# A change to a kernel

A Trainium2 kernel in raw Bass. Each change is traced through the code before it is run; then its result is given, and at the end why.

## The inputs

From the reference program:

~~~python
D_MODEL = 1024
BATCH = 1
SEQ = 256
DEPTH = 4
CHUNK = 64
N_MIXERS = 3
HEAD_DIM = 64
N_HEADS = D_MODEL // HEAD_DIM
D_FF = -(-8 * D_MODEL // (3 * 256)) * 256
RMS_EPS = 1e-6
ROPE_THETA = 10000.0
RW_DECAY_LORA = max(32, int(round(1.8 * D_MODEL ** 0.5 / 32)) * 32)
RW_AAA_LORA = max(32, int(round(1.8 * D_MODEL ** 0.5 / 32)) * 32)
RW_MV_LORA = max(32, int(round(1.3 * D_MODEL ** 0.5 / 32)) * 32)
RW_GATE_LORA = max(32, int(round(0.6 * D_MODEL ** 0.8 / 32)) * 32)
RW_GN_EPS = HEAD_DIM * 1e-5
SB_QBLOCK = 128
DS_TOPK_MAX = 256
DS_IDX_HEADS = 8
DS_IDX_DIM = 64
DS_QBLOCK = CHUNK
DS_IN_WIDTH = 3 * D_MODEL + DS_IDX_HEADS * DS_IDX_DIM + DS_IDX_DIM + DS_IDX_HEADS
N_RWKV = (DEPTH + 2) // 3
N_SB = (DEPTH + 1) // 3
N_DSA = DEPTH // 3
DEPTH_2 = 2
H_NA = 4
H_DIL = 6
H_GQ = 6
H_GKV = 2
NA_W = H_NA * HEAD_DIM
DIL_W = H_DIL * HEAD_DIM
GQ_W = H_GQ * HEAD_DIM
GKV_W = H_GKV * HEAD_DIM
D_MIX = NA_W + DIL_W + GQ_W
GRID_W = 64
NA_KH_MAX = 8
NA_KW = 16
def setup_inputs(seed=0):
    out = dict(first_inputs(seed))
    for name, value in second_inputs(seed + 1).items():
        if name != "x":
            out[name + "_2"] = value
    return out
def setup_inputs(seed=0):
    import zlib
    import numpy as np
    out = dict(_drawn_inputs(seed))
    spreads = {}
    factors = {'norm_ffn': 2.986,
     'rw_w1': 8.0,
     'rw_w2': 8.0,
     'rw_v0': 45.346,
     'rw_v1': 17.867,
     'rw_k_k': 4.075,
     'rw_ln_w': 5.504,
     'ds_q_norm': 8.0,
     'ds_k_norm': 8.0,
     'q_norm_g_2': 4.538,
     'k_norm_g_2': 4.429,
     'out_norm_g_2': 2.856,
     'norm2_g_2': 3.694,
     'conv_b_2': 5.477,
     'rw_v2': 6.867,
     'rpb_2': 3.196}
    for name, (base, spread) in spreads.items():
        noise = np.random.default_rng([zlib.crc32(name.encode()), seed]).standard_normal(out[name].shape)
        drawn = base * np.exp(spread * noise) if base else spread * noise
        out[name] = jnp.asarray(drawn.astype(out[name].dtype))
    for name, factor in factors.items():
        out[name] = (out[name] * factor).astype(out[name].dtype)
    return out
~~~

## The kernel

This version passes the check below. Parts that the changes do not touch are left out, as marked.

~~~python
import numpy as np
import concourse.bass as bass
from concourse import mybir
from contextlib import ExitStack, contextmanager
D, S, P = 1024, 256, 128
KT = D // P
NT = S // P
NH, HD = 16, 64
F_FF = 2816
FT = F_FF // P
CH = 64
N_SEL, IDX_HEADS = 64, 8
# ... lines 13 to 21 left out
UNITS = {"rwkv": 38, "stick": 32, "dsa": 38, "multi": 32, "ffn": 44}
TAB = {}
_at = 0
# ... lines 25 to 32 stand in the diff
VEC = {}
_at = 0
for _n, _w in ([(f"mix_g{i}", KT) for i in range(6)] + [(f"ffn_g{i}", KT) for i in range(6)]
# ... lines 36 to 44 left out
class Steps:
    def __init__(self, eng, sem):
        self.eng, self.sem, self.n, self.off = eng, sem, 0, 0
    def did(self, ins):
        ins.then_inc(self.sem, 1)
        self.n += 1
    def settle(self):
        self.eng.wait_ge(self.sem, self.off + self.n)
    @contextmanager
    def repeat(self, count, per, first=0):
        with self.eng.Fori(first, first + count) as i:
            before, self.off = self.n, i * per - first * per
            yield i
            assert self.n - before == per, (self.n - before, per)
        self.n, self.off = before + count * per, 0
# ... lines 60 to 83 left out
def build_program(nc, layers, x_in, wa, wd, tab_in, vec_in, na_in, out):
# ... lines 85 to 90 left out
    with ctx:
# ... lines 92 to 94 left out
        hT = sb("hT", [P, KT, S])
        sq = sb("sq", [P, KT, S])
        qkv = sb("qkv", [P, 29, S])
        vtok = sb("vtok", [P, NT, D])
        oT = sb("oT", [P, KT, S])
# ... lines 100 to 102 left out
        tab = sb("tab_sb", [P, TAB_W])
        vec = sb("vec_sb", [P, VEC_W])
        planes = sb("planes", [P, 8, KT * S])
# ... lines 106 to 108 left out
        work = sb("work", [P, 8, S])
# ... lines 110 to 112 left out
        def split(name, shape, offset):
            return nc.alloc_sbuf_tensor_at(name, shape, f32r, offset=offset)
# ... lines 115 to 123 left out
        def T(name):
            a, w = TAB[name]
            return tab[:, a:a + w]
# ... lines 127 to 129 left out
                else vec[:, a + k:a + k + 1]
        B = [ctx.enter_context(nc.psum_tensor(f"bank{i}", [P, 512], f32)) for i in range(8)]
        sems = {}
# ... lines 133 to 148 stand in the diff
        s = sems
        N_CONST = 2
        block = ctx.enter_context(nc.Block())
        def zm_(h):
            return planes[:, 0, (h % 4) * 512:(h % 4) * 512 + 384]
        def ln_(h):
            return planes[:, 2, (h % 2) * 512:(h % 2) * 512 + 384]
        def lg_(h):
            return planes[:, 2, 1024 + (h % 2) * 512:1024 + (h % 2) * 512 + 384]
        def plane(j):
            return planes[:, j, :].rearrange("p (k t) -> p k t", k=KT)
        def norm_bank(m):
            return B[2] if m and plan[m - 1]["kind"] != "ffn" else B[6]
        CC = NT
        kk_, em, kb, bb, gate, bonus = plane(0), plane(3), plane(4), plane(5), plane(6), plane(7)
        kq = planes[:, 1:3, :].rearrange("p a (k c q t) -> p (a k) c q t", k=KT // 2, c=CC, q=2)
        sc = [qkv[:, 8 * c:8 * c + 8, :].rearrange("p a b -> p (a b)").rearrange("p (i n) -> p i n", i=4)
# ... lines 166 to 183 stand in the diff
                pe.wait_ge(s["xm_ready"], 48 * r + 8 * (j + 1))
                project(L, 8 * j, 8, x_split[j])
            def loaded(n):
                pe.wait_ge(a_loaded[(u + n) % 4], 16 * ((u + n) // 4 + 1))
                return ring_a[:, (u + n) % 4, :]
            def low(n, dst, m):
                pe.wait_ge(s["w_lo"], L["us"] + n + 1)
                return product(dst[:, 0:S], w_split[:, (u + n) % 4, :, :], x_split[m])
# ... lines 192 to 198 left out
            pe.wait_ge(s["proj_evac"], L["proj"] + 24)
# ... lines 200 to 216 left out
            for n in range(KT):
# ... lines 218 to 220 left out
                mm(B[n % 4][:, 0:S], T("head_ones"), sq[:, n, :], start=True, stop=True).then_inc(s["kk_sum"], 1)
            for n in range(KT):
                pe.wait_ge(s["rk_ready"], 8 * r + n + 1)
                if n >= 4:
                    pe.wait_ge(s["bonus_ready"], 8 * r + n - 3)
                mm(B[4 + n % 4][:, 0:S], T("head_ones"), hT[:, n, :], start=True, stop=True)\
                    .then_inc(s["rk_sum"], 1)
            pe.wait_ge(s["v_final"], 8 * r + 8)
# ... lines 229 to 231 left out
            pe.wait_ge(s["bonus_ready"], 8 * r + 8)
            for g in range(4):
                if g >= 2:
                    pe.wait_ge(s["kt_ready"], 4 * r + g - 1)
                src = kb if g < 2 else bb
                for i in range(4):
                    last = nc.tensor.transpose(B[2 + g % 2][:, i * P:(i + 1) * P], src[:, 4 * (g % 2) + i, 0:P],
                                               T("ident"))
# ... lines 240 to 328 stand in the diff
                    if n >= 2:
                        pe.wait_ge(s["gn_c"], 8 * r + n - 1)
                    mm(B[n % 2][:, 0:S], T("head_mean"), oT[:, n, :], start=True, stop=True)\
                        .then_inc(s["gn_mu"], 1)
                if n >= 2:
                    m = n - 2
                    pe.wait_ge(s["gn_sq"], 8 * r + m + 1)
                    if m >= 2:
                        pe.wait_ge(s["gn_std"], 8 * r + m - 1)
                    mm(B[2 + m % 2][:, 0:S], T("head_mean"), sq[:, m, :], start=True, stop=True)\
                        .then_inc(s["gn_var"], 1)
            out_proj(L, 30, rw_o_split, skipped=3)
        def rwkv_act(act, L, A, evac, xm_hi, out_split):
# ... lines 342 to 353 left out
            A(work[32:64, 6, :], B[2][32:64, 0:S], ACT.Copy).then_inc(s["lora1_ready"], 1)
            for n in range(KT):
# ... lines 356 to 361 left out
                A(gate[:, n, :], B[p][:, 0:S], ACT.Copy).then_inc(s["lora2_ready"], 1)
            for n in range(KT):
                act.wait_ge(s["kk_raw"], 8 * r + n + 1)
                A(sq[:, n, :], kk_[:, n, :], ACT.Square).then_inc(s["kk_sq"], 1)
            for n in range(KT):
# ... lines 367 to 370 left out
                act.wait_ge(s["mid_ready"], r + 1)
# ... lines 372 to 374 left out
                for c in range(CC):
                    cs = slice(c * P, (c + 1) * P)
                    A(dec[:, n, c, 1:P + 1], oT[:, n, cs], ACT.Exp, scale=-KAPPA,
                      bias=small[:, 2 * n + c:2 * n + c + 1])
                    last = A(em[:, n, cs], oT[:, n, cs], ACT.Exp, scale=KAPPA,
                             bias=small[:, 16 + 2 * n + c:17 + 2 * n + c])
                last.then_inc(s["dec_ready"], 1)
            for g in range(4):
# ... lines 383 to 424 stand in the diff
                    A(sq[:, n, :], oT[:, n, :], ACT.Square).then_inc(s["gn_sq"], 1)
                if n >= 1:
                    m = n - 1
                    act.wait_ge(s["gn_var"], 8 * r + m + 1)
                    if m >= 2:
                        act.wait_ge(s["gn_ready"], 8 * r + m - 1)
                    A(work[:, m % 2, :], B[2 + m % 2][:, 0:S], ACT.Sqrt, bias=T("gn_eps")).then_inc(s["gn_std"], 1)
            out_split(L, 30, rw_o_split, lambda n: act.wait_ge(s["gn_ready"], 8 * r + n + 1))
        def p_of(n):
            return n % 2
        def rwkv_dve(dve, L, v, step, lo, tokens_v, out_split, add_out):
# ... lines 436 to 441 left out
            def mixed(group, i, j):
# ... lines 443 to 447 left out
                v.scalar_tensor_tensor(out=work[:, j, :], in0=sq[:, k, :] if num else sq[:, ds(k, 1), :],
                                       scalar=vec[:, a + k:a + k + 1] if num else vec[:, ds(k + a, 1)],
                                       in1=hT[:, k, :] if num else hT[:, ds(k, 1), :],
                                       op0=ALU.mult, op1=ALU.add).then_inc(s["xm_raw"], 1)
# ... lines 452 to 474 left out
            dve.wait_ge(s["proj_evac"], L["proj"] + 24)
            for n in range(KT):
                K, R, Vt, t = qkv[:, 8 + n, :], qkv[:, n, :], qkv[:, 16 + n, :], work[:, n % 2, :]
                dve.wait_ge(s["lora2_ready"], 8 * r + n + 1)
                if j == 0:
                    v.tensor_copy(v_first[:, n, :], Vt).then_inc(s["v_final"], 1)
                else:
# ... lines 482 to 485 left out
                    v.tensor_tensor(Vt, Vt, work[:, 7, :], ALU.add).then_inc(s["v_final"], 1)
                v.tensor_scalar(kk_[:, n, :], K, V(f"k_k_{j}", n), None, ALU.mult).then_inc(s["kk_raw"], 1)
                step.did(v.tensor_scalar(t, bb[:, n, :], 1.0, V(f"k_a_{j}", n), ALU.subtract, ALU.mult))
                dve.wait_ge(s["kk_raw"], 8 * r + n + 1)
                step.settle()
                step.did(v.scalar_tensor_tensor(out=K, in0=t, scalar=1.0, in1=K, op0=ALU.add, op1=ALU.mult))
                step.did(v.tensor_tensor_scan(oT[:, n, :], T("scan_keep"), kb[:, n, :], 0.0, ALU.mult, ALU.add))
# ... lines 493 to 495 left out
                dve.wait_ge(s["v_final"], 8 * r + n + 1)
            mids = oT[:, :, :].rearrange("p k (c t) -> p (k c) t", c=CC)[:, :, P // 2 - 1:P // 2]
            step.did(v.tensor_scalar(small[:, 0:16].unsqueeze(2), mids, KAPPA, None, ALU.mult))
            v.tensor_scalar(small[:, 16:32].unsqueeze(2), mids, -KAPPA, None, ALU.mult).then_inc(s["mid_ready"], 1)
            for n in range(KT):
# ... lines 501 to 515 left out
                step.settle()
                v.tensor_tensor(bb[:, n, :], bb[:, n, :], em[:, n, :], ALU.mult).then_inc(s["keys_ready"], 1)
            v.tensor_tensor(small[:, 40:48].unsqueeze(2), small[:, 32:40].unsqueeze(2), dec[:, :, 0, P:P + 1],
                            ALU.mult).then_inc(s["factor_ready"], 1)
            for n in range(KT):
                dve.wait_ge(s["rk_sum"], 8 * r + n + 1)
                v.tensor_tensor(bonus[:, n, :], B[4 + n % 4][:, 0:S], qkv[:, 16 + n, :], ALU.mult)\
                    .then_inc(s["bonus_ready"], 1)
# ... lines 524 to 547 stand in the diff
                    v.tensor_tensor(oT[:, n, :], oT[:, n, :], B[n % 2][:, 0:S], ALU.subtract)\
                        .then_inc(s["gn_c"], 1)
                if n >= 2:
                    m = n - 2
                    y, sd = oT[:, m, :], work[:, m % 2, :]
                    dve.wait_ge(s["gn_std"], 8 * r + m + 1)
                    step.did(v.reciprocal(sd, sd))
                    step.settle()
                    step.did(v.tensor_tensor(y, y, sd, ALU.mult))
                    step.settle()
                    step.did(v.tensor_scalar(y, y, V(f"ln_w_{j}", m), V(f"ln_b_{j}", m), ALU.mult, ALU.add))
                    step.settle()
                    step.did(v.tensor_tensor(y, y, bonus[:, m, :], ALU.add))
                    step.settle()
# ... lines 562 to 584 stand in the diff
            sp.dma_start(tab[:, :], tab_in).then_inc(s["const_loaded"], 16)
            sp.dma_start(vec[:, :], vec_in).then_inc(s["const_loaded"], 16)
            def load(L, n, i=0):
# ... lines 588 to 590 left out
                elif u >= 4 or not isinstance(i, int):
# ... lines 592 to 619 left out
            sp.dma_start(out, xT[:, :, :]).then_inc(s["stored"], 16)
            sp.wait_ge(s["stored"], 16)
        @block.tensor
        def _(pe):
# ... lines 624 to 637 left out
            def unit(L, n, i, dst, x, skipped=0):
                pe.wait_ge(s["w_lo"], i * 4 + (L["us"] + n - skipped + 1))
                product(dst, w_split[:, (L["u"] + n) % 4, :, :], x).then_inc(s["a_used"], 1)
            def ffn(L):
# ... lines 642 to 645 left out
                def down(i, q, first=False, final=False):
                    pe.wait_ge(s["act_ready"], i * 2 + (FT * f + q + 1))
# ... lines 648 to 667 left out
            def project(L, first, count, x):
                with pe.Fori(0, count // 4) as i:
                    for j in range(4):
                        pe.wait_ge(s["proj_evac"], i * 4 + (L["proj"] + first + j - 3))
                        unit(L, first + j, i, B[4 + (first + j) % 4][:, 0:S], x)
            def project_one(L, n):
                pe.wait_ge(s["proj_evac"], L["proj"] + n - 3)
                unit(L, n, 0, B[4 + n % 4][:, 0:S], h_split)
            def transpose_v(L, dst_done=True):
                for g in range(4):
                    if g >= 2:
                        pe.wait_ge(s["vtok_ready"], L["vt"] + g - 1)
# ... lines 680 to 691 left out
            def stick(L):
# ... lines 693 to 697 left out
                def z(h):
                    po, t = HD * (h % 2), h // 2
# ... lines 700 to 713 left out
                def pv(h):
                    po, t = HD * (h % 2), h // 2
# ... lines 716 to 745 left out
            def softmax_heads(L):
                H, O = L["heads"], L["pairs"]
                def scores(h):
                    po, t = HD * (h % 2), h // 2
                    if h >= 2:
                        pe.wait_ge(s["sm_ready"], H + h - 1)
                    for qt in range(NT):
                        last = mm(B[h % 2][:, qt * S:(qt + 1) * S], qkv[po:po + HD, t, qt * P:(qt + 1) * P],
                                  qkv[po:po + HD, 8 + t, :], start=True, stop=True)
                    last.then_inc(s["s_done"], 1)
# ... lines 756 to 765 left out
                def pv(h):
                    po, t = HD * (h % 2), h // 2
# ... lines 768 to 782 left out
            def dsa(L):
# ... lines 784 to 803 left out
                for i in range(IDX_HEADS):
                    po, t = HD * (i % 2), 24 + i // 2
# ... lines 806 to 851 left out
        def _(act):
            A = nc.scalar.activation
            step = Steps(act, s["act_step"])
# ... lines 855 to 935 left out
            def stick(L):
# ... lines 937 to 958 left out
                def pair(t):
# ... lines 960 to 983 left out
            def softmax_heads(L):
# ... lines 985 to 999 left out
                def pair(t):
# ... lines 1001 to 1009 left out
            def dsa(L):
# ... lines 1011 to 1018 left out
                A(small[:, 16:32], B[5][:, 0:16], ACT.Copy,
                  scale=IDX_HEADS ** -0.5 * HD ** -0.5).then_inc(s["proj_evac"], 1)
# ... lines 1021 to 1041 left out
            def multi(L):
# ... lines 1043 to 1057 left out
                for seg, (a, b) in enumerate(SEGMENTS):
                    act.wait_ge(s["on_sum"], 3 * r + seg + 1)
                    A(work[:, seg, :], B[6 + seg % 2][:, S:2 * S], ACT.Sqrt, bias=T("eps"),
                      scale=1.0 / ((b - a) * P)).then_inc(s["on_std"], 1)
# ... lines 1062 to 1067 left out
        def _(dve):
            v = nc.vector
            step = Steps(dve, s["dve_step"])
# ... lines 1071 to 1188 left out
            def norm_rope(L, n, row, gained, rope):
# ... lines 1190 to 1192 left out
                dst = qkv[:, row, :]
# ... lines 1194 to 1208 left out
                else:
                    step.settle()
                    v.tensor_tensor(dst, x, r, ALU.mult).then_inc(s["qk_ready"], 1)
                dve.wait_ge(s["qk_ready"], g + 1)
            def softmax_heads(L, bias):
                H = L["heads"]
                def shifted(h):
# ... lines 1216 to 1219 left out
                    bb = bias(h)
                    if bb is None:
                        v.tensor_scalar(sm, B[h % 2][:, :], HD ** -0.5, None, ALU.mult).then_inc(s["sm_ready"], 1)
                    else:
                        v.scalar_tensor_tensor(out=sm, in0=B[h % 2][:, :], scalar=HD ** -0.5, in1=bb,
                                               op0=ALU.mult, op1=ALU.add).then_inc(s["sm_ready"], 1)
                    dve.wait_ge(s["sm_ready"], H + h + 1)
                    v.tensor_reduce(small[:, 2 * (h % 2):2 * (h % 2) + 2], sm.rearrange("p (a b) -> p a b", a=NT),
                                    AX.X, ALU.max, negate=True).then_inc(s["nmx_ready"], 1)
# ... lines 1229 to 1242 left out
            def dsa(L):
# ... lines 1244 to 1249 left out
                sc = planes[:, 4, 0:512]
# ... lines 1251 to 1277 left out
            def multi(L):
# ... lines 1279 to 1292 left out
                for seg, (a, b) in enumerate(SEGMENTS):
# ... lines 1294 to 1296 left out
                    for n in range(a, b):
                        v.scalar_tensor_tensor(out=oT[:, n, :], in0=oT[:, n, :], scalar=V(f"out_g{L['idx']}", n),
# ... lines 1299 to 1302 left out
            for L in plan:
                norm(L, f"ffn_g{L['idx']}" if L["kind"] == "ffn" else f"mix_g{MIXER_GAIN[L['kind'], L['idx']]}")
                dict(ffn=ffn, stick=stick, dsa=dsa, multi=multi,
# ... lines 1306 to 1316 stand in the diff
SEGMENTS = [(0, 2), (2, 5), (5, 8)]
MIXER_GAIN = {("rwkv", 0): 0, ("stick", 0): 1, ("dsa", 0): 2, ("rwkv", 1): 3, ("multi", 0): 4, ("multi", 1): 5}
def constants():
    t = np.zeros((P, TAB_W), np.float32)
    def put(name, a):
        o, w = TAB[name]
        t[:, o:o + w] = a
# ... lines 1324 to 1341 left out
    def inv(theta, dim):
        f = np.float32
        return (f(theta) ** (-np.arange(0, dim, 2, dtype=f) / f(dim))).astype(f)
    half = np.arange(32, dtype=np.float32) / np.float32(32)
# ... lines 1346 to 1359 left out
    put("stick_neg", np.where(ok, 0.0, NEG))
    qq = (np.arange(NT)[None, :, None] * P + i[:, None, None])
    vis = q[None, None, :] < (qq // CH + 1) * CH
    put("visible", np.where(vis, 0.0, NEG).reshape(P, -1))
    delta = np.abs(q[None, None, :] - qq)
    count = sum(((delta % dd == 0) & (delta // dd <= (w // 2) // dd)).astype(np.int64)
                for w, dd in ((128, 1), (512, 4), (2048, 16)))
# ... lines 1367 to 1383 stand in the diff
def blocks(w):
    w = np.asarray(w)
    n = w.shape[1] // P
    return w.reshape(KT, P, n, P).transpose(2, 1, 0, 3).reshape(n, P, KT * P)
def padded(w, n):
    return np.concatenate([w, np.zeros((w.shape[0], n - w.shape[1]), w.dtype)], 1)
def layout(layers, I):
    A, Dn = [], []
# ... lines 1392 to 1427 left out
    def put(name, a):
        o, w = VEC[name]
        vec[:, o:o + w] = a
# ... lines 1431 to 1475 left out
~~~

## The check

Each version is built for the chip and then run in the instruction-level simulator with its race detector on. The run must end, and the outputs must be finite and agree with the reference within bounds. A version can fail by a data race, a semaphore race, a deadlock, NaN or inf, wrong values, a read of memory that it has not written, or a refusal by the build. The simulator fills memory that was never written with NaN and refuses most reads of bytes that still belong to an earlier tile.

## Change 1, to the kernel above

~~~diff
--- before.py
+++ after.py
@@ -25,8 +25,9 @@
 for _n, _w in [("ident", P), ("ones", P), ("tri", P), ("head_ones", P), ("head_mean", P),
                ("rot0", P), ("rot1", P), ("rot2", P), ("cos0", S), ("sin0", S), ("cos1", S), ("sin1", S),
                ("cos2", S), ("sin2", S), ("stick_neg", 3 * P), ("visible", 2 * S), ("dilated", 2 * S),
-               ("scan_keep", S), ("rw_mask", 4 * P), ("eps", 1), ("gn_eps", 1), ("pair_neg", P),
-               ("pair_neg_t", P)] + [(f"level{i}", P) for i in range(1, 7)]:
+               ("scan_keep", S), ("rw_mask", 3 * P), ("eps", 1), ("gn_eps", 1), ("same32", P),
+               ("place64", 64), ("eye32", 32)] + [(f"level{i}", P) for i in range(7)] \
+        + [(f"narrow{i}", 32 if i < 5 else 64) for i in range(6)]:
     TAB[_n] = (_at, _w)
     _at += _w
 TAB_W = _at
@@ -133,16 +134,16 @@
         class _S:
             pass
         for n in ("const_loaded x_loaded x_added sq_ready ssum_ready std_ready h_ready a_used d_used silu_ready "
-                  "act_ready conv_ready dve_step act_step pool_step proj_evac vtok_done vtok_ready stored "
+                  "act_ready conv_ready dve_step act_step proj_evac vtok_done vtok_ready stored "
                   "z_done zm_ready ln_ready sp_ready cum_done lg_ready p_ready pv_done ot_evac "
                   "s_done sm_ready nmx_ready e_ready pn_ready t_done pt_ready "
                   "nr_in nr_mm nr_std qk_ready idx_mm idx_relu idx_added wi_mm wi_ready sel_ready na_loaded "
                   "on_sq on_sum on_std on_ready "
                   "xx_ready xm_ready lora1_mm lora1_ready lora2_mm lora2_ready kk_sq kk_sum kk_std kk_done "
                   "cs_ready dec_ready rk_ready rk_sum keys_ready kt_mm kt_ready factor_ready score_mm score_ready "
-                  "inv_init lx_mm q_ready xn_mm xn_ready rhs_mm rhs_ready u_mm u_ready st_mm st_ready y_mm y_ready "
+                  "at_mm lt_ready x_wide xt_ready lx_mm q_ready xn_mm xn_ready rhs_mm rhs_ready u_mm u_ready st_mm st_ready y_mm y_ready "
                   "w_hi w_lo dn_hi dn_lo h_raw h_hi act_raw act_hi xm_raw xm_hi o_raw o_hi o_ready "
-                  "gn_mu gn_c gn_sq gn_var gn_std gn_ready kk_raw v_final bonus_ready mid_ready x_init").split():
+                  "gn_mu gn_c gn_sq gn_var gn_std gn_ready kk_raw v_final bonus_ready mid_ready").split():
             sems[n] = ctx.enter_context(nc.semaphore(n))
         a_loaded = [ctx.enter_context(nc.semaphore(f"a_loaded{i}")) for i in range(4)]
         d_loaded = [ctx.enter_context(nc.semaphore(f"d_loaded{i}")) for i in range(2)]
@@ -166,18 +167,33 @@
               for c in range(CC)]
         inv = [qkv[:, 16:24, :].rearrange("p a b -> p (a b)").rearrange("p (m i n) -> p m i n", m=4, i=4),
                planes[:, 3, :].rearrange("p (m i n) -> p m i n", m=4, i=4)]
-        X, XT, Q, LT = range(4)
+        LT, LT32, LT64, Q = range(4)
+        more = [hT[:, :, :].rearrange("p a b -> p (a b)"), planes[:, 0, :]]
+        wide = [m[:, 0:1024].rearrange("p (m i n) -> p m i n", m=2, i=4) for m in more]
+        XT, X = range(2)
+        qn = [m[:, 1024:1280] for m in more]
+        xn32 = [m[:, 1280:1536].rearrange("p (m i n) -> p m i n", m=2, i=4) for m in more]
+        xn64 = [m[:, 1536:2048].rearrange("p (m i n) -> p m i n", m=2, i=4) for m in more]
         sqf = sq[:, :, :].rearrange("p a b -> p (a b)")
         def lane(t, n):
             return t[:, n, :] if isinstance(n, int) else t[:, ds(n, 1), :]
         def heads_of(g):
             return [(i, 4 * g + i, 2 * g + i // 2, HD * (i % 2)) for i in range(4)]
+        def own(t, w):
+            return t.unsqueeze(2).broadcast_to([P, 4, P // w, w])
+        def block_mask(name, w, width=P):
+            a, _ = TAB[name]
+            return tab[:, a:a + width].rearrange("p (b j) -> p b j", j=w).unsqueeze(1)\
+                .broadcast_to([P, 4, width // w, w])
+        def blocked(t, w):
+            return t.rearrange("p i (b j) -> p i b j", j=w)
+        def width(lv):
+            return 32 if lv < 5 else 64 if lv == 5 else P
+        def step_no(G, lv, c):
+            return (7 * G + lv) * 2 + c + 1
         def four(name):
             a, w = TAB[name]
             return tab[:, a:a + w].unsqueeze(1).broadcast_to([P, 4, P])
-        def two(name):
-            a, w = TAB[name]
-            return tab[:, a:a + w].unsqueeze(1).broadcast_to([P, 2, P])
         def rwkv_pe(pe, L, product, project, transpose_v, out_proj):
             mm, u, r = nc.tensor.matmul, L["u"], L["rw"]
             for j in range(3):
@@ -240,89 +256,132 @@
                 last.then_inc(s["kt_mm"], 1)
             pe.wait_ge(s["vtok_ready"], L["vt"] + 4)
             pe.wait_ge(s["kt_ready"], 4 * r + 4)
-            for g in range(4):
+            def first_step(g):
                 G = 4 * r + g
-                if g:
-                    pe.wait_ge(s["y_ready"], 2 * G)
                 for c in range(CC):
-                    cs = slice(c * P, (c + 1) * P)
+                    if g:
+                        pe.wait_ge(s["xn_ready"], step_no(G - 1, 6, c))
                     for i, h, n, po in heads_of(g):
-                        if c:
-                            pe.wait_ge(s["score_ready"], 8 * G + i + 1)
-                        q = kq[po:po + HD, n, c, :, :].rearrange("p q t -> p (q t)")
-                        mm(B[i][:, 0:S], kb[po:po + HD, n, cs], q, start=True, stop=True)
-                        mm(B[i][:, S:2 * S], bb[po:po + HD, n, cs], q, start=True, stop=True)
-                        o = (i // 2) * P
-                        mm(B[6 - 2 * c + i % 2][:, o:o + P], kq[po:po + HD, n, c, 0, :], bb[po:po + HD, n, cs],
-                           start=True, stop=True).then_inc(s["score_mm"], 1)
-                for lv in range(1, 7):
-                    for c in range(CC):
-                        if lv == 1:
-                            pe.wait_ge(s["inv_init"], 2 * G + c + 1)
-                            if c == 0:
-                                pe.wait_ge(s["score_ready"], 8 * G + 8)
-                        else:
-                            pe.wait_ge(s["xn_ready"], (6 * G + lv - 2) * 2 + c + 1)
+                        last = mm(B[c + 2 * (i % 2)][:, (i // 2) * P:(i // 2 + 1) * P], bb[po:po + HD, n, c * P:(c + 1) * P],
+                                  kq[po:po + HD, n, c, 0, :], start=True, stop=True)
+                    last.then_inc(s["at_mm"], 1)
+            def level_product(g, lv):
+                G, w = 4 * r + g, width(lv)
+                for c in range(CC):
+                    if lv == 0:
+                        pe.wait_ge(s["lt_ready"], 2 * G + c + 1)
+                    elif lv < 5:
+                        pe.wait_ge(s["xn_ready"], step_no(G, lv - 1, c))
+                    else:
+                        pe.wait_ge(s["x_wide"], 4 * G + 2 * (lv - 5) + c + 1)
+                    for i in range(4):
+                        x = T("eye32") if lv == 0 else xn32[c][:, 0, i, :] if lv < 5 else \
+                            xn64[c][:, 0, i, :] if lv == 5 else wide[c][:, X, i, :]
+                        last = mm(B[c][:, i * w:(i + 1) * w], inv[c][:, (LT32, LT64, LT)[max(0, lv - 4)], i, :], x,
+                                  start=True, stop=True)
+                    last.then_inc(s["lx_mm"], 1)
+            def level_update(g, lv):
+                G, w = 4 * r + g, width(lv)
+                for c in range(CC):
+                    pe.wait_ge(s["q_ready"], step_no(G, lv, c))
+                    if lv:
+                        pe.wait_ge(s["xt_ready"], 6 * 2 * G + 2 * (lv - 1) + c + 1)
+                    if lv == 0:
+                        mm(B[2 + c][:, 0:4 * w], T("ident"), qn[c][:, 0:4 * w], start=True, stop=True)
+                    elif lv < 6:
                         for i in range(4):
-                            last = mm(B[c][:, i * P:(i + 1) * P], inv[c][:, LT, i, :], inv[c][:, X, i, :],
-                                      start=True, stop=True)
-                        last.then_inc(s["lx_mm"], 1)
-                    for c in range(CC):
-                        pe.wait_ge(s["q_ready"], (6 * G + lv - 1) * 2 + c + 1)
-                        if lv < 6:
-                            for i in range(4):
-                                mm(B[2 + c][:, i * P:(i + 1) * P], inv[c][:, XT, i, :], inv[c][:, Q, i, :],
-                                   start=True, stop=True)
-                        for i in range(4):
-                            last = mm(B[4 + c][:, i * P:(i + 1) * P], inv[c][:, Q, i, :], inv[c][:, XT, i, :],
-                                      start=True, stop=True)
-                        last.then_inc(s["xn_mm"], 1)
-                def right(c):
-                    for i, h, n, po in heads_of(g):
-                        b = B[6 + i % 2][:, c * P + (i // 2) * HD:c * P + (i // 2 + 1) * HD]
-                        last = mm(b, sc[c][:, i, 0:P], vtok[:, c, h * HD:(h + 1) * HD], start=True, stop=(c == 0))
-                        if c:
-                            o = (i // 2) * HD
-                            last = mm(b, kq[po:po + HD, n, 1, 0, :], work[po:po + HD, 4, o:o + HD],
-                                      start=False, stop=True)
-                    last.then_inc(s["rhs_mm"], 1)
-                def solve(c):
-                    pe.wait_ge(s["xn_ready"], (6 * G + 5) * 2 + c + 1)
-                    pe.wait_ge(s["rhs_ready"], 2 * G + c + 1)
-                    for i, h, n, po in heads_of(g):
-                        o = (i % 2) * P + (i // 2) * HD
-                        last = mm(B[c][:, i * HD:(i + 1) * HD], inv[c][:, XT, i, :], work[:, c, o:o + HD],
+                            mm(B[2 + c][:, i * w:(i + 1) * w], wide[c][:, XT, i, :], qn[c][:, i * w:(i + 1) * w],
+                               start=True, stop=True)
+                    o = 4 * w if lv < 6 else 0
+                    for i in range(4):
+                        x = T("eye32") if lv == 0 else xn32[c][:, 1, i, :] if lv < 5 else \
+                            xn64[c][:, 1, i, :] if lv == 5 else wide[c][:, XT, i, :]
+                        last = mm(B[2 + c][:, o + i * w:o + (i + 1) * w], inv[c][:, Q, i, :], x,
                                   start=True, stop=True)
-                    last.then_inc(s["u_mm"], 1)
-                def outputs(c):
-                    pe.wait_ge(s["u_ready"], 2 * G + c + 1)
-                    for i, h, n, po in heads_of(g):
-                        o = c * S + (i // 2) * P
-                        b = B[2 + i % 2][po:po + HD, o:o + P]
-                        mm(b, vtok[:, c, h * HD:(h + 1) * HD], sc[c][:, i, P:2 * P], start=True, stop=False)
-                        last = mm(b, work[:, 2 + c, i * HD:(i + 1) * HD], sc[c][:, i, 3 * P:4 * P],
-                                  start=False, stop=(c == 0))
-                        if c:
-                            last = mm(b, work[po:po + HD, 4, (i // 2) * HD:(i // 2 + 1) * HD],
-                                      kq[po:po + HD, n, 1, 1, :], start=False, stop=True)
-                    last.then_inc(s["y_mm"], 1)
-                right(0)
-                solve(0)
+                    last.then_inc(s["xn_mm"], 1)
+            def scores(g, c, half):
+                G = 4 * r + g
+                for i, h, n, po in heads_of(g)[2 * half:2 * half + 2]:
+                    k = 8 * G + 4 * c + i
+                    if c or half:
+                        pe.wait_ge(s["score_ready"], k - 1)
+                    b, cs = B[6 + i % 2], slice(c * P, (c + 1) * P)
+                    mm(b[:, 0:S], kb[po:po + HD, n, cs], kq[po:po + HD, n, c, :, :].rearrange("p q t -> p (q t)"),
+                       start=True, stop=True)
+                    mm(b[:, S:S + P], bb[po:po + HD, n, cs], kq[po:po + HD, n, c, 1, :],
+                       start=True, stop=True).then_inc(s["score_mm"], 1)
+            def right(g, c):
+                G = 4 * r + g
+                pe.wait_ge(s["score_ready"], 8 * G + 4 * c + 4)
+                if c:
+                    pe.wait_ge(s["st_ready"], G + 1)
+                for i, h, n, po in heads_of(g):
+                    b = B[4 + i % 2][:, c * P + (i // 2) * HD:c * P + (i // 2 + 1) * HD]
+                    last = mm(b, sc[c][:, i, 0:P], vtok[:, c, h * HD:(h + 1) * HD], start=True, stop=(c == 0))
+                    if c:
+                        o = (i // 2) * HD
+                        last = mm(b, kq[po:po + HD, n, 1, 0, :], work[po:po + HD, 4, o:o + HD],
+                                  start=False, stop=True)
+                last.then_inc(s["rhs_mm"], 1)
+            def solve(g, c):
+                G = 4 * r + g
+                pe.wait_ge(s["rhs_ready"], 2 * G + c + 1)
+                for i, h, n, po in heads_of(g):
+                    o = (i % 2) * P + (i // 2) * HD
+                    last = mm(B[6][:, c * S + i * HD:c * S + (i + 1) * HD], sc[c][:, i, 3 * P:4 * P],
+                              work[:, c, o:o + HD], start=True, stop=True)
+                last.then_inc(s["u_mm"], 1)
+            def state(g):
+                G = 4 * r + g
                 pe.wait_ge(s["u_ready"], 2 * G + 1)
                 for i, h, n, po in heads_of(g):
-                    b = B[4][po:po + HD, (i // 2) * HD:(i // 2 + 1) * HD]
+                    b = B[7][po:po + HD, (i // 2) * HD:(i // 2 + 1) * HD]
                     mm(b, sqf[:, n * P + po:n * P + po + HD], vtok[:, 0, h * HD:(h + 1) * HD],
                        start=True, stop=False)
                     last = mm(b, sqf[:, D + n * P + po:D + n * P + po + HD],
                               work[:, 2, i * HD:(i + 1) * HD], start=False, stop=True)
                 last.then_inc(s["st_mm"], 1)
-                outputs(0)
-                pe.wait_ge(s["st_ready"], G + 1)
-                pe.wait_ge(s["rhs_ready"], 2 * G + 1)
-                right(1)
-                solve(1)
-                pe.wait_ge(s["y_ready"], 2 * G + 1)
-                outputs(1)
+            def outputs(g, c):
+                G = 4 * r + g
+                pe.wait_ge(s["u_ready"], 2 * G + c + 1)
+                if c:
+                    pe.wait_ge(s["y_ready"], 2 * G + 1)
+                for i, h, n, po in heads_of(g):
+                    b = B[4 + i % 2][po:po + HD, S + (i // 2) * P:S + (i // 2 + 1) * P]
+                    mm(b, vtok[:, c, h * HD:(h + 1) * HD], sc[c][:, i, P:2 * P], start=True, stop=False)
+                    last = mm(b, work[:, 2 + c, i * HD:(i + 1) * HD], sc[c][:, i, 2 * P:3 * P],
+                              start=False, stop=(c == 0))
+                    if c:
+                        last = mm(b, work[po:po + HD, 4, (i // 2) * HD:(i // 2 + 1) * HD],
+                                  kq[po:po + HD, n, 1, 1, :], start=False, stop=True)
+                last.then_inc(s["y_mm"], 1)
+            for g in range(5):
+                if g < 4:
+                    first_step(g)
+                if g >= 2:
+                    outputs(g - 2, 1)
+                if g:
+                    scores(g - 1, 0, 0)
+                for lv in range(7):
+                    if g < 4:
+                        level_product(g, lv)
+                    if g:
+                        if lv in (0, 1, 2):
+                            scores(g - 1, (lv + 1) // 2, (lv + 1) % 2)
+                        if lv == 2:
+                            right(g - 1, 0)
+                        if lv == 3:
+                            solve(g - 1, 0)
+                        if lv == 4:
+                            state(g - 1)
+                            outputs(g - 1, 0)
+                        if lv == 5:
+                            right(g - 1, 1)
+                        if lv == 6:
+                            solve(g - 1, 1)
+                    if g < 4:
+                        level_update(g, lv)
+            outputs(3, 1)
             pe.wait_ge(s["y_ready"], 8 * r + 8)
             for n in range(KT + 2):
                 if n < KT:
@@ -383,42 +442,58 @@
                 act.wait_ge(s["kt_mm"], 4 * r + g + 1)
                 A(sqf[:, g * 512:(g + 1) * 512], B[2 + g % 2][:, :], ACT.Copy).then_inc(s["kt_ready"], 1)
             act.wait_ge(s["dec_ready"], 8 * r + 8)
-            for g in range(4):
+            def level_copy(g, lv):
                 G = 4 * r + g
-                for lv in range(1, 7):
-                    for c in range(CC):
-                        act.wait_ge(s["xn_mm"], (6 * G + lv - 1) * 2 + c + 1)
-                        if lv < 6:
-                            A(inv[c][:, X, :, :].rearrange("p i n -> p (i n)"), B[2 + c][:, :], ACT.Copy)
-                        A(inv[c][:, XT, :, :].rearrange("p i n -> p (i n)"), B[4 + c][:, :], ACT.Copy)\
-                            .then_inc(s["xn_ready"], 1)
-                def copy_rhs(c):
-                    act.wait_ge(s["rhs_mm"], 2 * G + c + 1)
-                    A(work[:, c, 0:P], B[6][:, c * P:(c + 1) * P], ACT.Copy)
-                    A(work[:, c, P:2 * P], B[7][:, c * P:(c + 1) * P], ACT.Copy).then_inc(s["rhs_ready"], 1)
-                def copy_u(c):
-                    act.wait_ge(s["u_mm"], 2 * G + c + 1)
-                    A(work[:, 2 + c, :], B[c][:, 0:S], ACT.Copy, scale=-1.0).then_inc(s["u_ready"], 1)
-                def copy_y(c):
-                    act.wait_ge(s["y_mm"], 2 * G + c + 1)
-                    for p in range(2):
-                        po = HD * p
-                        last = A(oT[po:po + HD, 2 * g:2 * g + 2, c * P:(c + 1) * P],
-                                 B[2 + p][po:po + HD, c * S:(c + 1) * S].rearrange("p (a b) -> p a b", a=2),
-                                 ACT.Copy)
-                    last.then_inc(s["y_ready"], 1)
-                copy_rhs(0)
-                copy_u(0)
-                act.wait_ge(s["st_mm"], G + 1)
-                act.wait_ge(s["factor_ready"], r + 1)
+                for c in range(CC):
+                    act.wait_ge(s["xn_mm"], step_no(G, lv, c))
+                    if lv < 5:
+                        dst, src = more[c][:, 1280:1536], B[2 + c][:, 0:S]
+                    elif lv == 5:
+                        dst, src = more[c][:, 1792:2048], B[2 + c][:, S:2 * S]
+                    else:
+                        dst, src = sc[c][:, :, 3 * P:4 * P], B[2 + c][:, :].rearrange("p (i n) -> p i n", i=4)
+                    A(dst, src, ACT.Copy).then_inc(s["xn_ready"], 1)
+            def copy_rhs(g, c):
+                act.wait_ge(s["rhs_mm"], 8 * r + 2 * g + c + 1)
+                A(work[:, c, 0:P], B[4][:, c * P:(c + 1) * P], ACT.Copy)
+                A(work[:, c, P:2 * P], B[5][:, c * P:(c + 1) * P], ACT.Copy).then_inc(s["rhs_ready"], 1)
+            def copy_u(g, c):
+                act.wait_ge(s["u_mm"], 8 * r + 2 * g + c + 1)
+                A(work[:, 2 + c, :], B[6][:, c * S:(c + 1) * S], ACT.Copy, scale=-1.0).then_inc(s["u_ready"], 1)
+            def copy_y(g, c):
+                act.wait_ge(s["y_mm"], 8 * r + 2 * g + c + 1)
+                for p in range(2):
+                    po = HD * p
+                    last = A(oT[po:po + HD, 2 * g:2 * g + 2, c * P:(c + 1) * P],
+                             B[4 + p][po:po + HD, S:2 * S].rearrange("p (a b) -> p a b", a=2), ACT.Copy)
+                last.then_inc(s["y_ready"], 1)
+            def copy_state(g):
+                act.wait_ge(s["st_mm"], 4 * r + g + 1)
+                if g == 0:
+                    act.wait_ge(s["factor_ready"], r + 1)
                 for t in range(2):
-                    last = A(work[:, 4, t * HD:(t + 1) * HD], B[4][:, t * HD:(t + 1) * HD], ACT.Copy,
+                    last = A(work[:, 4, t * HD:(t + 1) * HD], B[7][:, t * HD:(t + 1) * HD], ACT.Copy,
                              scale=small[:, 40 + 2 * g + t:41 + 2 * g + t])
                 last.then_inc(s["st_ready"], 1)
-                copy_y(0)
-                copy_rhs(1)
-                copy_u(1)
-                copy_y(1)
+            for g in range(5):
+                if g >= 2:
+                    copy_y(g - 2, 1)
+                for lv in range(7):
+                    if g:
+                        if lv == 2:
+                            copy_rhs(g - 1, 0)
+                        if lv == 3:
+                            copy_u(g - 1, 0)
+                        if lv == 4:
+                            copy_state(g - 1)
+                            copy_y(g - 1, 0)
+                        if lv == 5:
+                            copy_rhs(g - 1, 1)
+                        if lv == 6:
+                            copy_u(g - 1, 1)
+                    if g < 4:
+                        level_copy(g, lv)
+            copy_y(3, 1)
             for n in range(KT + 1):
                 if n < KT:
                     act.wait_ge(s["gn_c"], 8 * r + n + 1)
@@ -524,24 +599,66 @@
             tokens_v(L)
             dve.wait_ge(s["keys_ready"], 8 * r + 8)
             dve.wait_ge(s["bonus_ready"], 8 * r + 8)
-            for g in range(4):
+            def first_masks(g):
+                for c in range(CC):
+                    G = 4 * r + g
+                    dve.wait_ge(s["at_mm"], 2 * G + c + 1)
+                    a = TAB["rw_mask"][0]
+                    lt = inv[c][:, LT, :, :]
+                    for p in range(2):
+                        step.did(v.tensor_tensor(lt[:, p::2, :], B[c + 2 * p][:, 0:S].rearrange("p (i n) -> p i n", i=2),
+                                                 tab[:, a:a + P].unsqueeze(1).broadcast_to([P, 2, P]), ALU.mult))
+                    step.settle()
+                    step.did(v.tensor_tensor(lt, lt, four("ident"), ALU.add))
+                    step.settle()
+                    v.tensor_tensor(inv[c][:, LT32, :, :], lt, four("same32"), ALU.mult).then_inc(s["lt_ready"], 1)
+            def factor(g, lv):
+                G, w = 4 * r + g, width(lv)
+                for c in range(CC):
+                    dve.wait_ge(s["lx_mm"], step_no(G, lv, c))
+                    src = B[c][:, 0:4 * w].rearrange("p (i n) -> p i n", i=4)
+                    if lv < 6:
+                        a = TAB[f"narrow{lv}"][0]
+                        step.did(v.tensor_tensor(qn[c][:, 0:4 * w].rearrange("p (i n) -> p i n", i=4), src,
+                                                 tab[:, a:a + w].unsqueeze(1).broadcast_to([P, 4, w]), ALU.mult))
+                        step.settle()
+                    v.tensor_tensor(blocked(inv[c][:, Q, :, :], w), own(src, w), block_mask(f"level{lv}", w),
+                                    ALU.mult).then_inc(s["q_ready"], 1)
+            def widen(g, lv):
                 G = 4 * r + g
+                for c in range(CC):
+                    if lv == 4:
+                        dve.wait_ge(s["xn_ready"], step_no(G, lv, c))
+                        for m in range(2):
+                            last = v.tensor_tensor(blocked(xn64[c][:, m, :, :], 32),
+                                                   xn32[c][:, m, :, :].unsqueeze(2).broadcast_to([P, 4, 2, 32]),
+                                                   block_mask("place64", 32, 64), ALU.mult)
+                        last.then_inc(s["x_wide"], 1)
+                    if lv == 5:
+                        dve.wait_ge(s["xn_mm"], step_no(G, lv, c))
+                        v.tensor_tensor(blocked(wide[c][:, X, :, :], 64),
+                                        own(B[2 + c][:, 0:S].rearrange("p (i n) -> p i n", i=4), 64),
+                                        block_mask("head_ones", 64), ALU.mult).then_inc(s["x_wide"], 1)
+            def score_masks(g, c, half):
+                G = 4 * r + g
+                for i in (2 * half, 2 * half + 1):
+                    dve.wait_ge(s["score_mm"], 8 * G + 4 * c + i + 1)
+                    if g and not half:
+                        dve.wait_ge(s["y_mm"], 2 * G - 1 + c)
+                    v.tensor_tensor(sc[c][:, i, 0:3 * P], B[6 + i % 2][:, 0:3 * P], T("rw_mask"), ALU.mult)\
+                        .then_inc(s["score_ready"], 1)
+            for g in range(5):
+                if g < 4:
+                    first_masks(g)
                 if g:
-                    dve.wait_ge(s["y_mm"], 2 * G)
-                for c in range(CC):
-                    for i in range(4):
-                        dve.wait_ge(s["score_mm"], 8 * G + 4 * c + i + 1)
-                        v.tensor_tensor(sc[c][:, i, :], B[i][:, :], T("rw_mask"), ALU.mult)\
-                            .then_inc(s["score_ready"], 1)
-                    for p in range(2):
-                        v.tensor_tensor(inv[c][:, X, p::2, :],
-                                        B[6 - 2 * c + p][:, 0:S].rearrange("p (a b) -> p a b", a=2),
-                                        two("pair_neg"), ALU.mult).then_inc(s["x_init"], 1)
-                for lv in range(1, 7):
-                    for c in range(CC):
-                        dve.wait_ge(s["lx_mm"], (6 * G + lv - 1) * 2 + c + 1)
-                        v.tensor_tensor(inv[c][:, Q, :, :], B[c][:, :].rearrange("p (i n) -> p i n", i=4),
-                                        four(f"level{lv}"), ALU.mult).then_inc(s["q_ready"], 1)
+                    score_masks(g - 1, 0, 0)
+                for lv in range(7):
+                    if g < 4:
+                        factor(g, lv)
+                    if g and lv < 3:
+                        score_masks(g - 1, (lv + 1) // 2, (lv + 1) % 2)
+                    if g < 4:
+                        widen(g, lv)
             for n in range(KT + 2):
                 if n < KT:
                     dve.wait_ge(s["gn_mu"], 8 * r + n + 1)
@@ -562,23 +679,21 @@
                     v.tensor_tensor(y, y, gate[:, m, :], ALU.mult).then_inc(s["gn_ready"], 1)
             out_split(L, 30, rw_o_split, skipped=3)
             add_out(L, 30, skipped=3)
-        def rwkv_pool(pool, L, pstep):
+        def rwkv_pool(pool, L):
             r = L["rw"]
             g_ = nc.gpsimd
             for g in range(4):
                 G = 4 * r + g
-                for c in range(CC):
-                    m = inv[c]
-                    pool.wait_ge(s["score_ready"], 8 * G + 4 * c + 4)
-                    a2t = sc[c][:, :, 2 * P:3 * P]
-                    pstep.did(g_.tensor_tensor(m[:, XT, :, :], a2t, four("pair_neg_t"), ALU.mult))
-                    pstep.did(g_.tensor_tensor(m[:, LT, :, :], a2t, four("ident"), ALU.add))
-                    pstep.settle()
-                    pstep.did(g_.tensor_tensor(m[:, XT, :, :], m[:, XT, :, :], four("ident"), ALU.add))
-                    pool.wait_ge(s["x_init"], 4 * G + 2 * c + 2)
-                    pstep.settle()
-                    g_.tensor_tensor(m[:, X, :, :], m[:, X, :, :], four("ident"), ALU.add)\
-                        .then_inc(s["inv_init"], 1)
+                for lv in range(6):
+                    for c in range(CC):
+                        pool.wait_ge(s["xn_ready"], step_no(G, lv, c))
+                        w = width(lv)
+                        src = (xn32 if lv < 5 else xn64)[c][:, 1, :, :]
+                        g_.tensor_tensor(blocked(wide[c][:, XT, :, :], w), own(src, w),
+                                         block_mask("same32" if lv < 5 else "head_ones", w), ALU.mult)\
+                            .then_inc(s["xt_ready"], 1)
+                        if lv == 2:
+                            g_.tensor_tensor(inv[c][:, LT64, :, :], inv[c][:, LT, :, :], four("head_ones"), ALU.mult)
         @block.sync
         def _(sp):
             sp.dma_start(xT[:, :, :], x_in).then_inc(s["x_loaded"], 16)
@@ -1306,11 +1421,10 @@
                      rwkv=lambda L: rwkv_dve(dve, L, v, step, lo, tokens_v, out_split, add_out))[L["kind"]](L)
         @block.gpsimd
         def _(pool):
-            pstep = Steps(pool, s["pool_step"])
             pool.wait_ge(s["const_loaded"], 16 * N_CONST)
             for L in plan:
                 if L["kind"] == "rwkv":
-                    rwkv_pool(pool, L, pstep)
+                    rwkv_pool(pool, L)
                 if L["kind"] == "multi":
                     pool.wait_ge(s["h_ready"], 8 * (L["hs"] + 1))
                     pool.dma_start(planes[:, 5, :], na_in[L["idx"], :, :]).then_inc(s["na_loaded"], 16)
@@ -1367,17 +1481,21 @@
     put("dilated", np.where(count > 0, np.log(np.maximum(count, 1)), NEG).reshape(P, -1))
     put("scan_keep", np.where(q % P == 0, 0.0, 1.0)[None, :])
     strict, incl = i[:, None] < i[None, :], i[:, None] <= i[None, :]
-    put("rw_mask", np.concatenate([strict, incl, strict, incl], 1))
+    put("rw_mask", np.concatenate([strict, incl, incl], 1))
     put("eps", EPS)
     put("gn_eps", GN_EPS)
-    pair = (i[:, None] // 2 == i[None, :] // 2) & (i[:, None] > i[None, :])
-    put("pair_neg", -1.0 * pair)
-    put("pair_neg_t", -1.0 * pair.T)
-    for lv in range(1, 7):
+    put("same32", i[:, None] // 32 == i[None, :] // 32)
+    put("place64", np.arange(64)[None, :] // 32 == (i[:, None] // 32) % 2)
+    put("eye32", i[:, None] % 32 == np.arange(32)[None, :])
+    for lv in range(7):
         n = 1 << lv
         blk = ((i[:, None] // (2 * n) == i[None, :] // (2 * n)) & ((i[:, None] // n) % 2 == 1)
                & ((i[None, :] // n) % 2 == 0))
-        put(f"level{lv}", np.eye(P) - blk)
+        full = np.eye(P) - blk
+        put(f"level{lv}", full)
+        if lv < 6:
+            w = 32 if lv < 5 else 64
+            put(f"narrow{lv}", np.take_along_axis(full, i[:, None] // w * w + np.arange(w)[None, :], 1))
     return t
 def cols(vv):
     return np.asarray(vv).reshape(-1, P).T
~~~

### Trace

Step 1. Inventory.
- TAB: `rw_mask` shrinks to 3P, `pair_neg*` go; `same32`, `place64`, `eye32`, `level0` and `narrow0..5` come.
- Semaphores: `inv_init`, `x_init`, `pool_step` go; `at_mm`, `lt_ready`, `x_wide`, `xt_ready` come.
- Helpers: `inv` slots become LT, LT32, LT64, Q; `more` = hT and plane 0 hold wide (0:1024), qn (1024:1280), xn32 (1280:1536), xn64 (1536:2048).
- PE: per-group code becomes a five-trip pipeline; chain banks 0-3, right and outputs banks 4-5, scores banks 6-7, solve bank 6, state bank 7.
- ACT: copies reordered; final XT goes to `sc[c][:, :, 3 * P:4 * P]`.
- DVE: first_masks, factor, widen, score_masks.
- Pool: widens XT, builds LT64.
- Constants: matching tables.

Step 2. Table size: -256 -128 +128 (level0) +128 +64 +32 +224 = +192 floats, 768 bytes per partition. The total cannot be formed from the printed lines. Every new TAB name has a `put`.

Step 3. Narrow algebra. `eye32` is `i % 32 == j`, the packed identity. With LT32 block diagonal, row p of the product touches only its own block, so the packed width-32 result is right through lv 4. At lv 4 `place64` spreads 32 to 64, and at lv 5 `head_ones` spreads 64 to 128, provided it holds the 64-block ones, a value not printed. LT comes from strict-masked bb·kq plus identity, the same quantity as the old third score block. Head order: PE writes `B[c + 2 * (i % 2)]` column (i//2)·P, and DVE stores it to `lt[:, p::2]`; i = 0,2 and 1,3 match.

Step 4. Counts. step_no(0,0,0)=1, step_no(0,6,1)=14, step_no(1,0,0)=15; seven levels times two. xt_ready gets 12 per group: PE at lv 1 waits 12G+1 and 12G+2, at lv 6 12G+11 and 12G+12. x_wide gets 4: lv 5 waits 4G+1,2 and lv 6 waits 4G+3,4. score_ready stays 8 per group. All agree.

Step 5. Could the pipeline deadlock? Trip g=1: first_step waits xn_ready 13 and 14, from ACT's trip 0. At lv 2 ACT wants rhs_mm before its level_copy; PE issues right(0,0) before update lv 2, and right needs score_ready 4, which DVE gives at lv 0. DVE's `y_mm` wait for group 1 is 1, then 2; PE issues outputs(0,0) in trip 1 and outputs(0,1) at the start of trip 2, ahead of scores(1,..). No cycle appears.

Step 6. Is LT64 published? The Pool write carries no increment, but the lv 3 increments follow it. Each Q7 core does its share in order, and completion needs all eight cores with their writes landed. PE's lv 4 update waits for lv 3's xt_ready before the lv 5 product reads LT64, so that read is covered. LT is overwritten for the next group only after at_mm, which PE reaches after the old group's lv 6 xt_ready wait. Closed.

Step 7. Does XT in sc collide between groups? level_copy(g,6) waits for the xn_mm of update(g,6), which PE issues after solve(g-1,1); the Trainium skill's TensorE page says matmuls complete in program order. The old XT is therefore read before it is replaced.

Step 8. Bank 6 between scores and solve, trip g=1, group G=0. The PE calls are scores(0,0,0); lv 0 scores(0,0,1); lv 1 scores(0,1,0); lv 2 scores(0,1,1), then right(0,0) and update lv 2; lv 3 product, then solve(0,0). In scores(0,1,1), i=2 gives k=6, waits score_ready 5 and writes B[6] columns 0:384; i=3 waits 6 and writes B[7]. DVE reads B[6] for i=2 in score_masks(0,1,1) and posts score_ready 7.
solve(0,0) writes `B[6][:, c * S + i * HD:...]`, columns 0:256. Has anything waited for 7? Its only own wait is `rhs_ready` 1, from ACT copy_rhs(0,0), which waits rhs_mm 1, from right(0,0), which waits score_ready 4. The largest score_ready wait reached so far is 6.

Step 9. Does the inverse chain supply the missing order? The lv 3 product waits xn_ready of lv 2, which follows update lv 2, which waits q_ready of lv 2. DVE's trip is `factor(g, lv)` and then `score_masks(...)`, so that q_ready is posted before the read of i=2. The lv 2 xt_ready wait concerns lv 1's Pool work. The q_ready wait at lv 3 stands in level_update, after solve. No path runs from the DVE read to the solve write. The same bytes, B[6] columns 0:256, are written by PE while DVE may still be reading them. In trip g=4 the chain is absent and the wait set is thinner still. This is an unordered write after read.

Step 10. Bank 7: state(0) writes columns 0:128 at lv 4. By then update lv 3 has waited q_ready of lv 3, which DVE posts after score_masks, so trips 1 to 3 are covered. In trip 4 no factor runs, and state(3) has only u_ready, again with no link to score_ready 8G+8.

Step 11. Banks 2 and 3 at lv 5: DVE widen waits xn_mm and reads `B[2 + c][:, 0:S]`; ACT level_copy waits for the same xn_mm and reads `B[2 + c][:, S:2 * S]`. Nothing orders the two. The Trainium skill's PSUM page counts two different engines on one bank and quadrant as a collision, reads against reads included. This arises already in group 0.

Step 12. Banks 4 and 5 at the drain: right(3,1) waits score_ready and `st_ready`, while ACT posts st_ready before copy_y(3,0) reads columns S:2S. PE then writes columns P:2P of the same banks, unordered. In earlier trips the lv 5 x_wide wait, fed by ACT's lv 4 copy, closes this.

Step 13. Weighing. Waits and counts reach the end, and the algebra holds on the printed lines. The group 0 bank sharing of step 11 comes first in time, if read against read is reported. The certain one is step 8: overlapping bytes of bank 6, PE write against DVE read, with no chain of waits. A race report is expected ahead of any wrong value.

Verdict before the run: it fails with a data race (chance of passing: 6 in 100).

### Result

The version failed with a data race.

~~~text
PsumBankConflict: PSUM bank conflict (core 0): Activation READ(bank2) and the earlier DVE READ(bank2) both use PSUM bank 2, partitions 0-31, and nothing orders them: the earlier instruction is DVE instruction #300 and engine Activation is only synchronized with DVE instructions through #297.
Prior Instruction I-15269 : DVE TensorTensor wait:S[xn_mm]>=11 out=[dt.float32@hT_set+512:[[2048, 128], [1, 512]]] in=[dt.float32@bank2_set:[[512, 128], [64, 4], [0, 2], [1, 64]], dt.float32@tab_sb_set+384:[[5954, 128], [0, 4], [1, 128]]] op=AluOpType.mult  update:S[x_wide]++1
Current Instruction I-10886 : ACT Activation wait:S[xn_mm]>=11 out=[dt.float32@hT_set+1792:[[2048, 128], [1, 256]]] in=[dt.float32@bank2_set+256:[[512, 128], [1, 256]], 0, 1, 0] func=ActivationFunctionType.Copy  update:S[xn_ready]++1
~~~

## Trying a fix

Step 11 found it: bank2 is read by DVE #300 (`widen`, lv 5) and ACT's `level_copy`, both after xn_mm 11. ACT must wait for x_wide. Steps 8, 10 and 12 need PE waits too; in trip 4, right(3,0) likewise races copy_y(2,1).

~~~diff
--- before.py
+++ after.py
@@ -314,4 +314,5 @@
                 G = 4 * r + g
                 pe.wait_ge(s["score_ready"], 8 * G + 4 * c + 4)
+                pe.wait_ge(s["y_ready"], 2 * G + c)
                 if c:
                     pe.wait_ge(s["st_ready"], G + 1)
@@ -327,4 +328,5 @@
                 G = 4 * r + g
                 pe.wait_ge(s["rhs_ready"], 2 * G + c + 1)
+                pe.wait_ge(s["score_ready"], 8 * G + 8)
                 for i, h, n, po in heads_of(g):
                     o = (i % 2) * P + (i // 2) * HD
@@ -450,4 +452,5 @@
                         dst, src = more[c][:, 1280:1536], B[2 + c][:, 0:S]
                     elif lv == 5:
+                        act.wait_ge(s["x_wide"], 4 * G + c + 3)
                         dst, src = more[c][:, 1792:2048], B[2 + c][:, S:2 * S]
                     else:
~~~

x_wide 4G+c+3 is the lv 5 increment and needs no ACT copy of that level, so no cycle forms. Score_ready 8G+8 frees banks 6 and 7 before solve and state; y_ready 2G+c frees banks 4 and 5 before right. Each awaited count is posted by work whose PE part is already issued. Left-out lines and the narrow algebra remain the risk of a second fault. Chance of passing: 80 in 100.

The patched version passed the check.

The pass confirms that the three waits together order these accesses and cause no deadlock; the patched version was not run on a chip. The `x_wide` wait cures the reported fault and gives up the overlap of ACT's lv 5 copy with DVE's read of the same bank. No run tested any hunk alone, so the need for the `score_ready` and `y_ready` waits rests on the code. The older `y_ready` wait in `outputs` is now redundant.

## Why change 1 failed

The unit is the PSUM bank and its 32-partition quadrant, so disjoint columns do not separate two engines, and one PE increment that releases both does not order them. Before the change ACT alone read banks 2 and 3 during the levels, while DVE read banks 0 and 1.

The Trainium skill's PSUM page measured a ScalarE read with a VectorE read on one bank and quadrant raising `PSUM_COLLISION`, disjoint columns included. On a chip. The harm comes whenever the reads overlap in time: error status 1004 and mostly wrong read data. This kernel on a chip is not run.

The trace in hindsight. Step 11 decided it: same `xn_mm` wait, same bank, two readers, group 0.

Step 13 ranks badly. "The certain one is step 8" sets that race above the pair of step 11, which is just as unordered and is met first, in trip 0; the doubt "if read against read is reported" is settled by the message.

Step 8's bank 6 race holds on recount: solve(0,0) is covered only up to `score_ready` 6, while the read posts 7. The patched version waits for 8G+8 in `solve`, which also covers step 10's bank 7 in trip 4. Step 12's drain race is closed there by `y_ready` 2G+1. The trace missed its twin, right(3,0) against copy_y(2,1), closed by `y_ready` 2G. None of these was reported by a run.

Step 3 rested on the unprinted values of `head_ones`.

To carry over. When a change splits the evacuation of one PSUM bank between ScalarE and VectorE on the same 32-partition quadrant, check that one read is ordered after the other, directly or through a chain of waits: disjoint columns and a shared wait on the matmul do not order them. In a software pipeline, also recheck the drain trip, where the waits of the absent stage are gone.
